# A change to a kernel

A Trainium2 kernel in Tile for eight cores. Each change is traced through the code before it is run; then its result is given, and at the end why.

## The inputs

From the reference program:

~~~python
D_MODEL = 1024
BATCH = 1
SEQ = 512
DEPTH = 1
CHUNK = 64
EPS = 1e-6
NEG_INF = -1e30
CONV_CH = 512
CONV_K = 31
N_Q_HEADS = 8
N_KV_HEADS = 2
HEAD_DIM = 64
Q_GROUP = N_Q_HEADS // N_KV_HEADS
ATTN_WIDTH = N_Q_HEADS * HEAD_DIM
KV_WIDTH = N_KV_HEADS * HEAD_DIM
WINDOW = 128
WINDOW_CHUNKS = WINDOW // CHUNK
BAND = WINDOW_CHUNKS * CHUNK
N_BRANCH = 2
OFF_CONV = 0
OFF_Q = OFF_CONV + 2 * CONV_CH
OFF_K = OFF_Q + ATTN_WIDTH
OFF_V = OFF_K + KV_WIDTH
OFF_GATE = OFF_V + KV_WIDTH
IN_COLS = OFF_GATE + N_BRANCH * D_MODEL
PEER_HEADS = 8
PEER_NKEYS = 128
PEER_N = PEER_NKEYS * PEER_NKEYS
PEER_QDIM = 256
PEER_HALF = PEER_QDIM // 2
PEER_TOPK = 16
PEER_BLOCK = 128
N_MOD = 6
kernel_name = "hybrid_conv_swa_peer_block"
_drawn_inputs = setup_float32
def setup_float32(seed: int = 0) -> dict:
    key = jax.random.key(0)
    ks = jax.random.split(key, 24)
    f32 = jnp.float32
    nrm = lambda k, shape, sc: jax.random.normal(k, shape, f32) * sc
    return {
        "x": nrm(ks[0], (BATCH, SEQ, D_MODEL), 1.0),
        "c": nrm(ks[1], (BATCH, D_MODEL), 1.0),
        "w_ada": nrm(ks[2], (DEPTH, D_MODEL, N_MOD * D_MODEL), D_MODEL ** -0.5),
        "b_ada": nrm(ks[3], (DEPTH, N_MOD * D_MODEL), 0.02),
        "g_norm1": 1.0 + nrm(ks[4], (DEPTH, D_MODEL), 0.02),
        "w_in": nrm(ks[5], (DEPTH, D_MODEL, IN_COLS), D_MODEL ** -0.5),
        "w_dw": nrm(ks[6], (DEPTH, CONV_K, CONV_CH), CONV_K ** -0.5),
        "b_dw": nrm(ks[7], (DEPTH, CONV_CH), 0.02),
        "ln_g": 1.0 + nrm(ks[8], (DEPTH, CONV_CH), 0.02),
        "ln_b": nrm(ks[9], (DEPTH, CONV_CH), 0.02),
        "w_conv_out": nrm(ks[10], (DEPTH, CONV_CH, D_MODEL), CONV_CH ** -0.5),
        "w_attn_out": nrm(ks[11], (DEPTH, ATTN_WIDTH, D_MODEL), ATTN_WIDTH ** -0.5),
        "attn_sinks": nrm(ks[12], (DEPTH, N_Q_HEADS), 0.5),
        "w_out": nrm(ks[13], (DEPTH, D_MODEL, D_MODEL), D_MODEL ** -0.5),
        "g_norm2": 1.0 + nrm(ks[14], (DEPTH, D_MODEL), 0.02),
        "w_pq": nrm(ks[15], (DEPTH, D_MODEL, PEER_HEADS * PEER_QDIM), D_MODEL ** -0.5),
        "sub_keys": nrm(ks[16], (DEPTH, PEER_HEADS, 2, PEER_NKEYS, PEER_HALF), PEER_HALF ** -0.5),
        "peer_u": nrm(ks[17], (DEPTH, PEER_N, D_MODEL), D_MODEL ** -0.5),
        "peer_v": nrm(ks[18], (DEPTH, PEER_N, D_MODEL), PEER_TOPK ** -0.5),
        "g_final": 1.0 + nrm(ks[19], (D_MODEL,), 0.02),
    }
def setup_float32(seed=0):
    import zlib
    import numpy as np
    out = dict(_drawn_inputs(seed))
    spreads = {}
    factors = {'b_ada': 2.745,
     'g_norm1': 5.462,
     'b_dw': 6.081,
     'ln_g': 27.589,
     'ln_b': 27.118,
     'attn_sinks': 8.0,
     'g_norm2': 16.569,
     'g_final': 7.839}
    for name, (base, spread) in spreads.items():
        noise = np.random.default_rng([zlib.crc32(name.encode()), seed]).standard_normal(out[name].shape)
        drawn = base * np.exp(spread * noise) if base else spread * noise
        out[name] = jnp.asarray(drawn.astype(out[name].dtype))
    for name, factor in factors.items():
        out[name] = (out[name] * factor).astype(out[name].dtype)
    return out
def setup_inputs():
    return {k: jnp.asarray(v).astype(jnp.bfloat16) for k, v in setup_float32(0).items()}
~~~

## The kernel

This version passes the check below. Parts that the changes do not touch are left out, as marked.

~~~python
import math
import numpy as np
import concourse.bass as bass
from concourse import mybir
BF = mybir.dt.bfloat16
F32 = mybir.dt.float32
I32 = mybir.dt.int32
ALU = mybir.AluOpType
ACT = mybir.ActivationFunctionType
AX = mybir.AxisListType
GROUPS = [list(range(8))]
CORES = ("core_a", "core_b", "hbm")
EPS = 1e-6
def input_shard_spec():
    return {
        "w_dw": (None, None, CORES),
        "b_dw": (None, CORES),
        "attn_sinks": (None, CORES),
        "w_pq": (None, None, CORES),
        "sub_keys": (None, CORES, None, None, None),
        "peer_u": (None, CORES, None),
        "peer_v": (None, CORES, None),
    }
def _core_table():
    q = np.arange(64)[:, None]
    j = np.arange(128)[None, :]
    dist = np.abs(q + 64 - j).astype(np.float32)
    out = np.zeros((8, 128, 256), np.float32)
    for h in range(8):
        b = -(2.0 ** (-(h + 1))) * dist
        first = b.copy()
        first[:, :64] = -1e30
        out[h, :64, 0:128], out[h, 64:, 0:128] = first, b
        out[h, :64, 128:256], out[h, 64:, 128:256] = b, b
    return out
def _parity_table():
    out = np.zeros((8, 128, 3), np.float32)
    for h in range(8):
        out[h, :, h % 2] = 1.0
    out[:, :64, 2], out[:, 64:, 2] = 1.0, 0.5
    return out
def kernel(tc, ins, outs):
    nc = tc.nc
    pid = nc.partition_id()
    V, S, T, P, SY = nc.vector, nc.scalar, nc.tensor, nc.gpsimd, nc.sync
    table = nc.inline_tensor(_core_table(), name="core_table")
    ptable = nc.inline_tensor(_parity_table(), name="parity_table")
    from contextlib import ExitStack
    with ExitStack() as st:
        sb = st.enter_context(tc.sbuf_pool(name="sb", bufs=1))
        ps = st.enter_context(tc.psum_pool(name="ps", bufs=1))
        cur = [sb]
        def tl(shape, dt, name, tag=None, bufs=None, pool=None):
            kw = {}
            if tag:
                kw["tag"] = tag
            if bufs:
                kw["bufs"] = bufs
            return (pool or cur[0]).tile(shape, dt, name=name, **kw)
        def mmt(name, shape=(128, 512), dt=F32):
            return ps.tile(list(shape), dt, name=name, tag="mm", bufs=2)
        def hht(name, shape=(128, 512), dt=F32):
            return ps.tile(list(shape), dt, name=name, tag="hh", bufs=3)
        def trt(name, shape=(128, 1024), dt=BF):
            return ps.tile(list(shape), dt, name=name, tag="tr", bufs=2)
        def smt(name, shape, dt=F32):
            return ps.tile(list(shape), dt, name=name, tag="sm", bufs=1)
        def bc(ap, shape):
            return ap.broadcast_to(shape)
        RS2 = (1.87663075, -1.25215872, 0.37552815)
        RS3 = (2.18937037, -2.19182603, 1.31553906, -0.31308415)
        def rsqrt(name, xx, shape, co=RS2, fill=lambda: None):
            yy = tl(shape, I32, name + "_y", tag="rq_y" + str(shape[1]))
            V.tensor_scalar(yy[:], xx.bitcast(I32), -0.5, float(0x5F3759DF), ALU.mult, ALU.add)
            yf = yy[:].bitcast(F32)
            uu = tl(shape, F32, name + "_u", tag="rq_u" + str(shape[1]))
            ww = tl(shape, F32, name + "_w", tag="rq_w" + str(shape[1]))
            n = len(co) - 1
            A = math.copysign(abs(co[n]) ** (1 / n), co[n])
            fill()
            V.scalar_tensor_tensor(uu[:], yf, A, yf, ALU.mult, ALU.mult)
            fill()
            V.tensor_tensor(uu[:], uu[:], xx, ALU.mult)
            w = uu
            for i in range(n - 1, 0, -1):
                fill()
                V.scalar_tensor_tensor(ww[:], w[:], co[i] / A ** i, uu[:], ALU.add, ALU.mult)
                w = ww
            fill()
            V.scalar_tensor_tensor(yf, w[:], co[0], yf, ALU.add, ALU.mult)
            return yf
        def after(inst, *befores):
            for b in befores:
                tc.add_manual_dep(inst.ins, b.ins.name,
                                  mybir.DependencyInfo(mybir.DependencyClass.Sync, mybir.DependencyReason.DATA),
                                  reason="load order")
            return inst
        bulk = []
        def load(out, in_, depth=4):
            d = SY.dma_start(out=out, in_=in_)
            if len(bulk) >= depth:
                after(d, bulk[-depth])
            bulk.append(d)
            return d
        def exchange(dst, src, pat, kind):
            with tc.collective(replica_groups=GROUPS, shared_outs=[dst], sems=1) as cc:
                inc = cc.remote_dma_broadcast_einops(dst, src, remote_sem=cc.sems[0], **{kind: pat})
                cc.wait_inc(cc.sems[0], inc, acquire=[dst])
        def alltoall(dst, src):
            exchange(dst, src, "R p S f -> S p R f", "rearrange")
        def allgather(dst, src):
            return exchange(dst, src, "R p f -> S p R f", "repeat")
# ... lines 113 to 133 left out
        iota8 = tl([128, 128, 8], BF, "iota8")
        ident = tl([128, 128], BF, "ident")
        on512 = tl([128, 128], BF, "on512")
        on1024 = tl([128, 128], BF, "on1024")
        eps1 = tl([1, 128], BF, "eps1")
        ones1 = tl([1, 128], BF, "ones1")
        iota_i = tl([128, 128], I32, "iota_i")
        iota_b = tl([128, 128], BF, "iota_b")
        iota16 = tl([128, 16, 16], BF, "iota16")
        SEG = [(0, 1, 16), (1, 1, 8), (2, 2, 5), (4, 4, 3), (8, 8, 1)]
        NS = sum(n * m for _, n, m in SEG)
        pos_i = tl([128, NS], I32, "pos_i")
        early = tc.sbuf_pool(name="early", bufs=1)
        cur[0] = early.__enter__()
        manual = st.enter_context(ExitStack())
        ET = mybir.EngineType
        manual.enter_context(tc.manual_schedule(engines={ET.PE, ET.Activation, ET.DVE, ET.SP, ET.Pool}))
        ident_f = tl([128, 128], F32, "ident_f")
        P.memset(ident_f[:], 0.0)
        P.affine_select(out=ident_f[:], in_=ident_f[:], compare_op=ALU.not_equal, fill=1.0, base=0,
                        pattern=[[-1, 128]], channel_multiplier=1)
        P.iota(iota_i[:], pattern=[[1, 128]], base=0, channel_multiplier=0)
        o = 0
        for a0, na, nb in SEG:
            P.iota(pos_i[:, o:o + na * nb].rearrange("p (a b) -> p a b", a=na), pattern=[[16, na], [1, nb]],
                   base=a0 * 16, channel_multiplier=0)
            o += na * nb
        rows2 = tl([32, 128], BF, "rows2")
        wz = tl([128, 512], BF, "wz", tag="za")
        V.memset(wz[:], 0.0)
        ones_b = tl([128, 128], BF, "ones_b")
        V.memset(ones_b[:], 1.0)
        V.memset(rows2[:], 0.0)
        bz = tl([128, 5], F32, "bz")
        V.memset(bz[:], 0.0)
        V.memset(on512[:], 1.0 / 512)
        V.memset(on1024[:], 1.0 / 1024)
        V.memset(eps1[:], EPS)
        V.memset(ones1[:], 1.0)
        V.tensor_copy(ident[:], ident_f[:])
        id2 = tl([128, 64], BF, "id2")
        V.tensor_tensor(id2[:], ident_f[:, 0:64], ident_f[:, 64:128], ALU.add)
        V.tensor_copy(iota_b[:], iota_i[:])
        V.tensor_copy(iota8[:], bc(iota_b[:].unsqueeze(2), [128, 128, 8]))
        V.tensor_copy(iota16[:], bc(iota_b[:, 0:16].unsqueeze(2), [128, 16, 16]))
        kT = tl([64, 576], F32, "kT")
        P.memset(kT[:, 0:64], 0.0)
        vT = tl([64, 576], BF, "vT")
        P.memset(vT[:, 0:64], 0.0)
        up = tl([128, 272], BF, "up")
        P.memset(up[:], 0.0)
        rowc = tl([8, 128], BF, "rowc")
        rowb = tl([6, 128], BF, "rowb")
        rows = tl([24, 128], BF, "rows")
        warm = tl([1, 128], F32, "warm")
        x = tl([128, 4, 1024], BF, "x", tag="e1")
        xr = ins["x"][0].rearrange("(t p) d -> p t d", p=128)
        S.dma_start(out=rowc[:], in_=ins["c"][0].rearrange("(k p) -> k p", p=128))
        for i in range(2):
            SY.dma_start(out=x[:, i], in_=xr[:, i])
        S.activation(warm[:], ones1[:], ACT.Tanh)
        bar = ins["b_ada"][0]
        cc1 = tc.collective(replica_groups=GROUPS, shared_outs=[mod1[:]], sems=1)
        col1 = cc1.__enter__()
        P.dma_start(out=rows[0:8], in_=ins["g_norm1"][0].rearrange("(k p) -> k p", p=128))
        P.dma_start(out=rows2[0:15], in_=ins["w_dw"][0][0:30].rearrange("(i two) c -> i (two c)", two=2))
        P.dma_start(out=rows2[15:16, 0:64], in_=ins["w_dw"][0][30:31])
        P.dma_start(out=rows2[17:32], in_=ins["w_dw"][0][1:31].rearrange("(i two) c -> i (two c)", two=2))
        P.dma_start(out=rows2[16:17, 64:128], in_=ins["w_dw"][0][0:1])
        P.dma_start(out=ptab[:], in_=ptable[bass.ds(pid, 1)].rearrange("o p j -> (o p) j"))
        wada = tl([128, 8, 256], BF, "wada")
        wr = ins["w_ada"][0].rearrange("(k p) n -> p k n", p=128)
        for i in range(2):
            SY.dma_start(out=wada[:, 4 * i:4 * i + 4], in_=wr[:, 4 * i:4 * i + 4, bass.ds(pid * 256, 256)])
        SY.dma_start(out=rowb[0:2], in_=bar[bass.ds(pid * 256, 256)].rearrange("(k p) -> k p", p=128))
        for i in (2, 3):
            SY.dma_start(out=x[:, i], in_=xr[:, i])
        idle = hht("idle")
        def keep_warm(n):
            for _ in range(n):
                T.matmul(idle[:], ones_b[:], wz[:], start=True, stop=True)
        keep_warm(6)
        tp = trt("tp_rows", (128, 64))
        T.transpose(tp[:, 0:8], rowc[:], ident[0:8, 0:8])
        V.tensor_copy(vca[:, 0:8], tp[:, 0:8])
        cT, bada = vca[:, 0:8], vca[:, 8:14]
        g1v, g2v, gfv = vec[:, 0:8], vec[:, 8:16], vec[:, 16:24]
        th = tl([128, 8], F32, "th")
        S.activation(th[:], cT, ACT.Tanh, scale=0.5)
        V.tensor_scalar(th[:], th[:], 0.5, 0.5, ALU.mult, ALU.add)
        cond = tl([128, 8], F32, "cond")
# ... lines 225 to 227 left out
        V.tensor_tensor(cc2[:, :, 1], cond[:], cc2[:, :, 0], ALU.subtract)
        xT = tl([128, 8, 512], BF, "xT", tag="e3")
        ssq = tl([128, 4], F32, "ssq")
        junk = tl([128, 1024], BF, "junk", tag="b5")
        tpxs = {}
        def xt_pe(t):
            tpx = tpxs[t] = trt("tpx")
            for k in range(8):
                T.transpose(tpx[:, k * 128:(k + 1) * 128], x[:, t, k * 128:(k + 1) * 128], ident[:])
            S.activation(junk[:], x[:, t], ACT.Square, accum_out=ssq[:, t:t + 1])
        def xt_dve(t):
            V.tensor_copy(xT[:, :, t * 128:(t + 1) * 128], tpxs[t][:].rearrange("p (k c) -> p k c", k=8))
        def modulation(w, n, b0, dst, tag, send=True):
            mps = mod_pe(w, n, tag)
            return mod_dve(mps, n, b0, dst, tag, send)
        def mod_pe(w, n, tag):
            mps = smt("mod_ps" + tag, (128, n, 2))
            for m in range(n):
                for k in range(8):
                    T.matmul(mps[:, m, :], w[:, k, m * 128:(m + 1) * 128], cc2[:, k, :], start=(k == 0), stop=(k == 7))
            return mps
        def mod_dve(mps, n, b0, dst, tag, send):
            own = tl([128, n], F32, "modo" + tag) if send else dst
            V.tensor_tensor(own[:], mps[:, :, 0], bada[:, b0:b0 + n], ALU.add)
            last = V.tensor_tensor(own[:], own[:], mps[:, :, 1], ALU.add)
            if send:
                inc = col1.remote_dma_broadcast_einops(dst, own[:], remote_sem=col1.sems[0], repeat="R p f -> S p R f")
                col1.wait_inc(col1.sems[0], inc, acquire=[dst])
                cc1.__exit__(None, None, None)
            return last
        xt_pe(0)
# ... lines 259 to 262 left out
        tpg = smt("tp_g", (128, 64), BF)
        T.transpose(tpg[:, 0:2], rowb[0:2], ident[0:2, 0:2])
        V.tensor_copy(vca[:, 8:10], tpg[:, 0:2])
        mod_own = modulation(wada, 2, 0, mod1[:], "1")
        xt_pe(2)
        xt_dve(2)
        tpb = smt("tp_b", (128, 64), BF)
        T.transpose(tpb[:, 0:8], rows[0:8], ident[0:8, 0:8])
        gate = V.tensor_copy(vec[:, 0:8], tpb[:, 0:8])
        xt_pe(3)
        xt_dve(3)
        win = tl([128, 8, 576], BF, "win", tag="e2")
        W = ins["w_in"][0].rearrange("(k p) n -> p k n", p=128)
        kv = pid // 4
        pieces = [(128, 64, pid * 64), (192, 64, pid * 64 + 512), (0, 64, pid * 64 + 1024), (64, 64, kv * 64 + 1536),
                  (512, 64, kv * 64 + 1664), (256, 256, pid * 256 + 1792)]
        for i in range(6):
            d0, n, off = pieces[i]
            ld = SY.dma_start(out=win[:, :, d0:d0 + n], in_=W[:, :, bass.ds(off, n)])
            if i == 2:
                after(ld, mod_own)
# ... lines 284 to 290 left out
        wada2 = tl([128, 8, 512], BF, "wada2", tag="e1")
        small = [lambda: SY.dma_start(out=rows3[0:4], in_=ins["ln_g"][0].rearrange("(k p) -> k p", p=128)),
                 lambda: SY.dma_start(out=rows3[4:8], in_=ins["ln_b"][0].rearrange("(k p) -> k p", p=128)),
                 lambda: SY.dma_start(out=rows3[8:9, 0:64], in_=ins["b_dw"][:, :]),
                 lambda: SY.dma_start(out=rows3[8:9, 64:128], in_=ins["b_dw"][:, :]),
                 lambda: SY.dma_start(out=tab[:], in_=table[bass.ds(pid, 1)].rearrange("o p j -> (o p) j")),
                 lambda: SY.dma_start(out=sink[:], in_=ins["attn_sinks"][:, :].broadcast_to([128, 1])),
                 lambda: SY.dma_start(out=rowb[2:6], in_=bar[bass.ds(pid * 512 + 2048, 512)].rearrange("(k p) -> k p", p=128)),
                 lambda: SY.dma_start(out=keys[:], in_=ins["sub_keys"][0][0].rearrange("s n d -> n s d")),
                 lambda: SY.dma_start(out=rows[8:16], in_=ins["g_norm2"][0].rearrange("(k p) -> k p", p=128)),
                 lambda: SY.dma_start(out=rows[16:24], in_=ins["g_final"].rearrange("(k p) -> k p", p=128))]
        def next_small():
            if small:
                small.pop(0)()
# ... lines 305 to 318 left out
        V.scalar_tensor_tensor(G1[:], sc1, 1.0, g1v, ALU.add, ALU.mult)
        wg = tl([128, 8, 576], BF, "wg", tag="e0")
        wlo = tl([128, 8, 128], BF, "wlo")
        ms = tl([128, 4], F32, "ms")
        filler = [lambda k=k: V.tensor_scalar(wg[:, k, 128:256], win[:, k, 128:256], G1[:, k:k + 1], None, ALU.mult) for k in range(3, 8)]
        keep_warm(2)
        wd = tl([128, 2, 16], BF, "wd")
        dwm = tl([128, 16, 2, 64], BF, "dwm")
        def dwm_tt(e, i0, n):
            for a in range(2):
                e.tensor_tensor(dwm[:, i0:i0 + n, a], bc(id2[:].unsqueeze(1), [128, n, 64]),
                                bc(wd[:, a, i0:i0 + n].unsqueeze(2), [128, n, 64]), ALU.mult)
        def fill():
            if filler:
                filler.pop(0)()
        def scale_s(o0, ks):
            for k in ks:
                S.activation(wg[:, k, o0:o0 + 128], win[:, k, o0:o0 + 128], ACT.Copy, scale=G1[:, k:k + 1])
        scale_s(128, range(3))
        scale_s(0, range(8))
        fill()
        V.tensor_scalar(ms[:], ssq[:], 1.0 / 1024, EPS, ALU.mult, ALU.add)
        rst = rsqrt("rst", ms[:], [128, 4], RS3, fill)
        while filler:
            fill()
        S1 = tl([128, 8, 2], BF, "S1")
        V.tensor_copy(S1[:, :, 0], sh1)
        V.tensor_tensor(S1[:, :, 1], sh1, S1[:, :, 0], ALU.subtract)
        rhl = tl([128, 2, 4], F32, "rhl")
        rhb = tl([128, 4], BF, "rhb")
        V.tensor_copy(rhb[:], rst)
        V.tensor_copy(rhl[:, 0], rhb[:])
        V.tensor_tensor(rhl[:, 1], rst, rhl[:, 0], ALU.subtract)
        dg = tl([128, 2, 4, 128], BF, "dg", tag="b3")
        for t in range(4):
            V.tensor_scalar(dg[:, 0, t], ident[:], rhl[:, 0, t:t + 1], None, ALU.mult)
        for t in range(4):
            V.tensor_scalar(dg[:, 1, t], ident[:], rhl[:, 1, t:t + 1], None, ALU.mult)
        wlt = tl([128, 4, 128], F32, "wlt", tag="b4")
        for a in range(2):
            ks = slice(4 * a, 4 * a + 4)
            P.tensor_tensor(wlt[:], win[:, ks, 0:128], bc(G1[:, ks].unsqueeze(2), [128, 4, 128]), ALU.mult)
            P.tensor_tensor(wlo[:, ks], wlt[:], wg[:, ks, 0:128], ALU.subtract)
        MB = [(0, 128), (128, 128), (256, 128), (384, 128), (512, 64)]
        bps = {}
        def zmm(m, z=None, ks=range(8), w=None, first=True, last=True):
            o0, n = MB[m]
            first, last = first and z is None, last and 7 in ks
            z = z or mmt("z%d" % m)
            for k in ks:
                T.matmul(z[:n], wg[:, k, o0:o0 + n] if w is None else w[:, k], xT[:, k, :],
                         start=(k == ks[0] and first), stop=(k == ks[-1] and last))
            return z
        def zsum(m):
            o0, n = MB[m]
            b = bps[m] = smt("bz%d" % m, (128, 2))
            for k in range(8):
                T.matmul(b[:n], win[:, k, o0:o0 + n], S1[:, k], start=(k == 0), stop=(k == 7))
        def zbias(m):
            n, b = MB[m][1], bps[m]
            sc = {0: 1.0, 4: 1.0, 1: ptab[:, 2:3], 2: 0.5, 3: 0.5}[m]
            V.tensor_scalar(bz[:n, m:m + 1], b[:n, 0:1], b[:n, 1:2], sc, ALU.add, ALU.mult)
        zc = zmm(1, ks=(3, 0, 4, 1, 5, 2, 6, 7))
        zsum(1)
        tpw = trt("tp_w", (128, 64))
        T.transpose(tpw[:, 32:64], rows2[:], ident[0:32, 0:32])
        zbias(1)
        V.tensor_scalar(wd[:].rearrange("p a i -> p (a i)"), tpw[:, 32:64], 0.5, None, ALU.mult)
        dwm_tt(P, 8, 8)
        for o0, n in ((512, 64), (384, 128)):
            P.tensor_tensor(wg[:, :, o0:o0 + n], win[:, :, o0:o0 + n], bc(G1[:].unsqueeze(2), [128, 8, n]), ALU.mult)
        dwm_tt(V, 0, 4)
        zq = zmm(0, ks=range(4), last=False)
        rbp = hht("rbp")
        for a in range(2):
            T.matmul(rbp[:], ones_b[:], dg[:, a].rearrange("p t c -> p (t c)"), start=(a == 0), stop=(a == 1))
        rb = tl([128, 512], F32, "rb")
        zcs = tl([128, 512], F32, "zcs", tag="zcs")
        S.copy(zcs[:], zc[:])
        zmm(0, z=zq, ks=range(4, 8), last=False)
        zmm(0, z=zq, w=wlo, first=False)
        zt = tl([128, 512], F32, "zt", tag="b5")
        V.tensor_tensor(zt[:], zcs[:], rbp[:], ALU.mult)
        S.copy(rb[:], rbp[:])
        zb = tl([64, 512], BF, "zb", tag="b6")
        S.activation(zb[:], zt[64:128], ACT.Tanh, bias=bz[64:128, 1:2], scale=0.5)
        za = tl([64, 512], BF, "za", tag="za")
        V.tensor_scalar(za[:], zt[0:64], bz[0:64, 1:2], None, ALU.add)
        for a in range(2):
            V.scalar_tensor_tensor(up[64 * a:64 * a + 64, 15:271], zb[:, a::2], 1.0, za[:, a::2], ALU.add, ALU.mult)
        dwm_tt(V, 4, 4)
        yp = hht("yp", (128, 256))
        def taps(r):
            for i in r:
                T.matmul(yp[:], dwm[:, i].rearrange("p a c -> p (a c)"), up[:, i:i + 256], start=(i == 0), stop=(i == 15))
        zsum(0)
        tp3 = trt("tp_rows3", (128, 64))
        T.transpose(tp3[:, 0:9], rows3[:], ident[0:9, 0:9])
        taps(range(16))
        zbias(0)
        scale_s(256, range(8))
        qk = tl([128, 512], F32, "qk", tag="b4")
        V.tensor_tensor(qk[:], zq[:], rb[:], ALU.mult)
        qT = tl([64, 512], F32, "qT")
        V.tensor_scalar(qT[:], qk[0:64], bz[0:64, 0:1], 0.125, ALU.add, ALU.mult)
        bdw = tl([128, 1], F32, "bdw")
        V.tensor_scalar(lnv[:, 0:8], tp3[:, 0:8], 0.5, None, ALU.mult)
        V.tensor_copy(bdw[:], tp3[:, 8:9])
        S.activation(kT[:, 64:], qk[64:128], ACT.Identity, bias=bz[64:128, 0:1])
        sy = tl([64, 8, 64], BF, "sy")
        for a in range(2):
            sent = S.activation(sy[:].rearrange("p s (t two) -> p (s t) two", two=2)[:, :, a], yp[64 * a:64 * a + 64],
                                ACT.Identity, bias=bdw[64 * a:64 * a + 64])
        alltoall(ryy[:], sy[:])
        sp = hht("sp", (128, 4, 128))
        for c in range(8):
            h0 = 64 * (c % 2)
            T.matmul(sp[h0:h0 + 64, c // 2, :], qT[:, 64 * c:64 * c + 64], kT[:, 64 * c:64 * c + 128], start=True, stop=True)
        s = tl([128, 4, 128], F32, "s", tag="b3")
        bias = tab[:, 0:256].rearrange("p (v j) -> p v j", v=2)
        V.tensor_tensor(s[:, 0], sp[:, 0], bias[:, 0], ALU.add)
        V.tensor_tensor(s[:, 1:4], sp[:, 1:4], bc(bias[:, 1:2], [128, 3, 128]), ALU.add)
        nm = tl([128, 4], F32, "nm")
        V.tensor_reduce(nm[:], s[:], AX.X, ALU.max)
        sinkf = tl([128, 1], F32, "sinkf")
        V.tensor_copy(sinkf[:], sink[:])
        V.tensor_scalar(nm[:], nm[:], sinkf[:], -1.0, ALU.max, ALU.mult)
        den = tl([128, 4], F32, "den")
        es = tl([128, 4], F32, "es")
        def exps(r):
            for i in r:
                S.activation(s[:, i], s[:, i], ACT.Exp, bias=nm[:, i:i + 1], accum_out=den[:, i:i + 1])
        def ut(n=1, eng="s"):
            for _ in range(n):
                i = ut.i
                ut.i += 1
                tpu = hht("tpu", (128, 1024), BF)
                for k in range(8):
                    T.transpose(tpu[:, k * 128:(k + 1) * 128], ust[i // 8][:, i % 8, k * 128:(k + 1) * 128], ident[:])
                def evac(i=i, tpu=tpu):
                    (S.copy if eng == "s" else V.tensor_copy)(uT[:, :, i * 128:(i + 1) * 128], tpu[:].rearrange("p (k e) -> p k e", k=8))
                if eng == "d":
                    later.append(evac)
                else:
                    evac()
        ut.i = 0
        later = []
        ut(1)
        zv = zmm(4, ks=range(4))
        exps(range(2))
        for i in range(1, 4):
            after(load(wco[:, 1, i], wcr[1][:, i], 3), sent)
        for i in range(8):
            load(wout[:, i], wor[:, i], 3)
            if i in (5, 6):
                load(ust[0][:, i - 2], ur[:, i - 2], 3)
        misc = [tl([128, 512], F32, "misc%d" % i, tag=t) for i, t in enumerate(("b5", "zcs", "b4"))]
        def meansq(name, src, on, n, w=64):
            p = smt(name, (128, w))
            for r in range(n):
                T.matmul(p[:], on[:], src[:, r], start=(r == 0), stop=False)
            T.matmul(p[:], eps1[:], ones1[:, 0:w], start=False, stop=True)
            return p
        sg = tl([128, 8, 2, 64], BF, "sg")
        def gate_mult(g):
            V.tensor_tensor(misc[1 + g][:], zg[g][:], rb[:], ALU.mult)
        def gate_tanh(g):
            return S.activation(sg[:, :, g, :], misc[1 + g][:].rearrange("p (s t) -> p s t", s=8), ACT.Tanh, bias=bz[:, 2 + g:3 + g], scale=0.5)
        mup = smt("mup", (128, 64))
        for r in range(8):
            T.matmul(mup[:], on512[0:64], ryy[:, r], start=(r == 0), stop=(r == 7))
        zmm(4, z=zv, ks=range(4, 8))
        zsum(4)
        d = tl([128, 4, 64], F32, "d")
        for a in range(2):
            V.tensor_tensor(d[64 * a:64 * a + 64], ryy[:, a::2], bc(mup[0:64].unsqueeze(1), [64, 4, 64]), ALU.subtract)
        dsq = tl([128, 4, 64], BF, "dsq")
        S.activation(dsq[:], d[:], ACT.Square)
        exps(range(2, 4))
        S.activation(es[:], nm[:], ACT.Exp, bias=sinkf[:])
        dl = tl([128, 4, 64], F32, "dl")
        V.tensor_tensor(dl[:], d[:], bc(lnv[:, 0:4].unsqueeze(2), [128, 4, 64]), ALU.mult)
        zbias(4)
        V.tensor_tensor(misc[0][0:64], zv[0:64], rb[0:64], ALU.mult)
        ut(1)
        vap = meansq("vap", dsq, on512, 4)
        var = tl([128, 64], F32, "var")
        V.tensor_copy(var[:], vap[:])
        zg = {}
        zg[0] = zmm(2, ks=range(2))
        ut(1)
        vn = tl([128, 8, 64], BF, "vn")
        pb = tl([128, 4, 128], BF, "pb")
        filler += [lambda: V.tensor_scalar(vT[:, 64:], misc[0][0:64], bz[0:64, 4:5], None, ALU.add),
                   lambda: V.tensor_tensor(den[:], den[:], es[:], ALU.add),
                   lambda: V.reciprocal(den[:], den[:]),
                   lambda: V.tensor_tensor(pb[:], s[:], bc(den[:].unsqueeze(2), [128, 4, 128]), ALU.mult)]
        lr = rsqrt("lr", var[:], [128, 64], fill=fill)
        tpvs = []
        for a in range(2):
            tpv = trt("tpv", (128, 4, 64))
            tpvs.append(tpv)
            for c in range(4):
                T.transpose(tpv[:, c], vT[:, 256 * a + 64 * c:256 * a + 64 * c + 128], ident[0:64, 0:64])
        for a in range(2):
            S.copy(vn[:, 4 * a:4 * a + 4], tpvs[a][:])
        zmm(2, z=zg[0], ks=range(2, 8))
        zsum(2)
        V.tensor_tensor(d[:], dl[:], bc(lr.unsqueeze(1), [128, 4, 64]), ALU.mult)
        V.tensor_tensor(d[:], d[:], bc(lnv[:, 4:8].unsqueeze(2), [128, 4, 64]), ALU.add)
        tpp = trt("tpp", (128, 4, 128))
        for i in range(4):
            T.transpose(tpp[:, i], pb[:, i], ident[:])
        pT = tl([128, 4, 128], BF, "pT")
        S.copy(pT[:], tpp[:])
        zbias(2)
        gate_mult(0)
        zg[1] = zmm(3, ks=range(2))
        zsum(3)
        op = hht("op", (64, 512))
        for c in range(8):
            T.matmul(op[:, 64 * c:64 * c + 64], vn[:, c], pT[:, c // 2, 64 * (c % 2):64 * (c % 2) + 64],
                     start=True, stop=True)
        zmm(3, z=zg[1], ks=range(2, 8))
        lt = tl([128, 4, 64], F32, "lt")
        sy2 = tl([128, 4, 64], BF, "sy2")
        so = tl([64, 8, 64], BF, "so")
        rgs = [rg[:, :, 64 * g:64 * g + 64] for g in range(2)]
        own2 = tl([128, 4], F32, "own2")
        dsts = [ryo[:], rgs[0], rgs[1], mod2[:]]
        with tc.collective(replica_groups=GROUPS, shared_outs=dsts, sems=4) as cc:
            def send(j, src, **pat):
                return cc.remote_dma_broadcast_einops(dsts[j], src, remote_sem=cc.sems[j], **pat)
            a2a = dict(rearrange="R p S f -> S p R f")
            S.activation(lt[:], d[:], ACT.Tanh)
            S.copy(so[:].rearrange("p s t -> p (s t)"), op[:])
            incs = [send(0, so[:], **a2a)]
            sent = gate_tanh(0)
            incs.append(send(1, sg[:, :, 0], **a2a))
            V.scalar_tensor_tensor(sy2[:], lt[:], 1.0, d[:], ALU.add, ALU.mult)
            zbias(3)
            gate_mult(1)
            sent = gate_tanh(1)
            for i in range(5, 11):
                after(load(ust[i // 8][:, i % 8], ur[:, i], 3), sent)
            load(wpq[:, 0:4], wqr[:, 0:4], 3)
            load(wpq[:, 4:8], wqr[:, 4:8], 3)
            incs.append(send(2, sg[:, :, 1], **a2a))
            bap = mmt("bap", (128, 8, 64))
            for m in range(8):
                for r in range(4):
                    T.matmul(bap[:, m], wco[:, 0, r, m * 128:(m + 1) * 128], sy2[:, r], start=(r == 0), stop=(r == 3))
            for j in range(2):
                cc.wait_inc(cc.sems[j], incs[j], acquire=[dsts[j]])
            o4 = tl([128, 4, 64], BF, "o4")
            for a in range(2):
                V.tensor_copy(o4[64 * a:64 * a + 64], ryo[:, a::2])
            bbp = mmt("bbp", (128, 8, 64))
            for m in range(8):
                for r in range(4):
                    T.matmul(bbp[:, m], wco[:, 1, r, m * 128:(m + 1) * 128], o4[:, r], start=(r == 0), stop=(r == 3))
            t1 = tl([128, 4, 64], F32, "t1", tag="b5")
            t2 = tl([128, 4, 64], F32, "t2", tag="b3")
            mg = tl([128, 8, 64], BF, "mg", tag="b6")
            tpr = trt("tp_rowb", (128, 64))
            T.transpose(tpr[:, 0:6], rowb[:], ident[0:6, 0:6])
            mps = mod_pe(wada2, 4, "2")
            for g in range(2):
# ... lines 587 to 589 left out
                if g:
                    mod_dve(mps, 4, 2, own2[:], "2", False)
                V.scalar_tensor_tensor(t2[:], rgs[g][:, 4:8], 1.0, bbp[:, g::2], ALU.add, ALU.mult)
                if g == 0:
                    V.tensor_copy(vca[:, 10:14], tpr[:, 2:6])
                V.tensor_tensor(mg[:, g::2], t1[:], t2[:], ALU.add)
            incs.append(send(3, own2[:], repeat="R p f -> S p R f"))
            cc.wait_inc(cc.sems[3], incs[3], acquire=[dsts[3]])
        V.tensor_copy(xoT[:], xT[:, :, bass.ds(pid * 64, 64)])
        ut(2)
        tpk = trt("tpk", (128, 2, 128))
        for a in range(2):
            T.transpose(tpk[:, a], keys[:, a], ident[:])
        tpb2 = trt("tp_g2", (128, 64))
        T.transpose(tpb2[:, 0:24], rows[:], ident[0:24, 0:24])
        half = [slice(0, 4), slice(4, 8)]
        V.tensor_copy(vec[:, 8:24], tpb2[:, 8:24])
        V.scalar_tensor_tensor(G2[:], sc2, 1.0, g2v, ALU.add, ALU.mult)
        V.tensor_scalar(ga1h[:], ga1, 0.5, None, ALU.mult)
        HP = [(0, 3), (3, 3), (6, 2)]
        mops = [f("mop", (128, n, 64)) for f, (m0, n) in zip((mmt, mmt, hht), HP)]
        for mo, (m0, n) in zip(mops, HP):
            for m in range(n):
                for k in (0, 2, 4, 6, 1, 3, 5, 7):
                    T.matmul(mo[:, m], wout[:, k, (m0 + m) * 128:(m0 + m + 1) * 128], mg[:, k], start=(k == 0), stop=(k == 7))
        S.copy(kTo[:], tpk[:])
        early.__exit__(None, None, None)
        cur[0] = st.enter_context(tc.sbuf_pool(name="late", bufs=1, reuse_waits="tile"))
        h = tl([128, 8, 64], F32, "h")
# ... lines 619 to 630 left out
        quart = [slice(2 * a, 2 * a + 2) for a in range(4)]
        dsts = [n2a[:, :, ks].rearrange("p r k t -> p r (k t)") for ks in quart]
        dsts.append(kT16[:].rearrange("p (r s) n -> p r (s n)", r=8))
        with tc.collective(replica_groups=GROUPS, shared_outs=dsts, sems=5) as cc:
            incs = []
            def gather(src):
                j = len(incs)
                incs.append(cc.remote_dma_broadcast_einops(dsts[j], src, remote_sem=cc.sems[j], repeat="R p f -> S p R f"))
            for ks in quart:
                V.tensor_tensor(hn[:, ks], hn[:, ks], bc(hr.unsqueeze(1), [128, 2, 64]), ALU.mult)
                last = V.tensor_tensor(n2[:, ks], hn[:, ks], bc(sh2[:, ks].unsqueeze(2), [128, 2, 64]), ALU.add)
                gather(n2[:, ks].rearrange("p k t -> p (k t)"))
            gather(kTo[:].rearrange("p s n -> p (s n)"))
            for a in range(5):
# ... lines 645 to 651 left out
        def hidden(*tiles):
            for i in tiles:
                if i > 0 and ut.i < 16:
                    ut(1)
                hp = hht("hp")
                for k in range(8):
                    T.matmul(hp[:], uT[:, k, i * 128:(i + 1) * 128], n2a[:, :, k, :], start=(k == 0), stop=(k == 7))
                S.activation(gel[:, i], hp[:], ACT.Gelu)
        qps = [mmt("qp") for c in range(2)]
        for a in range(4):
            for c in range(2):
                for k in range(2 * a, 2 * a + 2):
                    T.matmul(qps[c][:], wpq[:, k, c * 128:(c + 1) * 128], n2a[:, :, k, :], start=(k == 0), stop=(k == 7))
        for c in range(2):
            qp = qps[c]
            (V.tensor_copy if c else S.copy)(qs[:, :, c, :], qp[:].rearrange("p (s t) -> p s t", s=8))
        qb = tl([128, 8, 2, 64], BF, "qb")
        alltoall(qb[:].rearrange("p h c t -> p h (c t)"), qs[:].rearrange("p s c t -> p s (c t)"))
# ... lines 670 to 672 left out
        for i in range(2):
            scp = mmt("scp", (128, 4, 128))
            for g in range(4):
                for h2 in range(2):
                    hd, hf = h2 * 4 + i * 2 + g // 2, g % 2
                    first = T.matmul(scp[h2 * 64:h2 * 64 + 64, g], qb[:, hd, hf], kT16[:, hd * 2 + hf], start=True, stop=True)
            V.scalar_tensor_tensor(key[:, 4 * i:4 * i + 4], scp[:].bitcast(I32), -128, bc(iota_i[:].unsqueeze(1), [128, 4, 128]),
                                   ALU.bitwise_and, ALU.bitwise_or)
        vs = [tl([128, 8, 1024], BF, "v%d" % i, tag="L%d" % i, pool=sb) for i in range(2)]
        vr = ins["peer_v"][0].rearrange("(i p) d -> p i d", p=128)
        for i in range(16):
            after(load(vs[i // 8][:, i % 8], vr[:, i]), first)
        keyf = key[:].bitcast(F32)
        key2 = tl([128, 8, 128], F32, "key2", tag="asnd1")
        vv = tl([128, 8, 16], F32, "vv")
        def top16(dst, src, tmp, n):
            for g0 in range(0, n, 2):
                for g in (g0, g0 + 1):
                    V.max(dst[:, g, 0:8], src[:, g])
                for g in (g0, g0 + 1):
                    V.match_replace(tmp[:, g], dst[:, g, 0:8], src[:, g], -3e38)
                for g in (g0, g0 + 1):
                    V.max(dst[:, g, 8:16], tmp[:, g])
        top16(vv, keyf, key2, 8)
        vq = vv[:].rearrange("p (h q) k -> p h q k", q=2)
        idi = tl([128, 8, 16], I32, "idi")
        V.tensor_scalar(idi[:], vv[:].bitcast(I32), 127, None, ALU.bitwise_and)
        hidden(2, 3)
        idx = tl([128, 8, 16, 16], BF, "idx", tag="fa", bufs=2)
# ... lines 702 to 721 left out
        V.tensor_scalar(pa[:, :, 0], best[:].bitcast(I32), 4, 15, ALU.logical_shift_right, ALU.bitwise_and)
        V.tensor_scalar(pa[:, :, 1], best[:].bitcast(I32), 15, None, ALU.bitwise_and)
        pab = tl([128, 8, 16], BF, "pab")
        V.tensor_copy(pab[:], pa[:].rearrange("p h q k -> p (h q) k"))
# ... lines 726 to 738 left out
        hidden(6, 7, 8)
        tpq = trt("tpq", (128, 3, 64))
        for q in range(3):
            for h2 in range(2):
                a = h2 * 64
                T.transpose(tpq[a:a + 64, q], pk[a:a + 64, q], ident[a:a + 64, a:a + 64])
        pkT = tl([128, 3, 64], BF, "pkT")
        V.tensor_copy(pkT[:], tpq[:])
        arxb = tl([128, 8 * 16 * 64], BF, "arxb", tag="L3", pool=sb)
        ACH = [(0, 32), (32, 16), (48, 16)]
        CH = [(0, 32), (32, 20), (52, 12)]
        arx = [arxb[:, 128 * t0:128 * (t0 + n)].rearrange("p (r i t) -> p r i t", r=8, i=16) for t0, n in ACH]
        for c, (c0, cn) in enumerate(ACH):
            asnd = tl([128, 8, 16, cn], BF, "asnd%d" % c, tag="asnd%d" % c)
            asv = asnd[:].rearrange("p s i t -> p (s i) t")
            for g in range(cn // 8):
# ... lines 755 to 757 left out
                def pbc(q):
                    return bc(pkT[:, q, t0:t0 + 8].unsqueeze(1), [128, 128, 8])
# ... lines 760 to 764 left out
                for q4 in range(2):
                    ap_ = (hht if t0 == 40 else mmt)("aps", (128, 4, 128))
                    for tt in range(4):
                        T.matmul(ap_[:, tt], oj[:, :, q4 * 4 + tt], oi[:, :, q4 * 4 + tt], start=True, stop=True)
                    S.copy(asv[:, :, g * 8 + q4 * 4:g * 8 + q4 * 4 + 4], ap_[:].rearrange("p t i -> p i t"))
            alltoall(arx[c].rearrange("p r i t -> p r (i t)"), asnd[:].rearrange("p s i t -> p s (i t)"))
        h2 = tl([128, 8, 64], F32, "h2")
# ... lines 772 to 774 left out
        def tk(c):
            return slice(CH[c][0], CH[c][0] + CH[c][1])
        def gate_experts(c):
            for i in range(16):
                g4 = gelt[:, i, :, ACH[c][0]:sum(ACH[c])]
                V.tensor_tensor(g4, g4, arx[c][:, :, i, :], ALU.mult)
        def project(c, d0, n, between={}, send=True, orx=None):
            cn = CH[c][1]
            osnd = tl([128, 8, n * cn], BF, "osnd", tag="osnd", bufs=2)
# ... lines 784 to 796 left out
            return c, d0, n, orx, osnd
        def combine(c, d0, n, orx, last=False):
            cn = CH[c][1]
            dbs = slice(d0, d0 + n)
            if last:
                osum = mmt("osp", (128, n * cn))
                for r in range(8):
                    T.matmul(osum[:], ident[:], orx[:, r], start=(r == 0), stop=(r == 7))
            else:
                osum = tl([128, n * cn], F32, "osum%d" % (n * cn))
                V.tensor_reduce(osum[:], orx[:].rearrange("p r x -> p x r"), AX.X, ALU.add)
            V.tensor_tensor(h2[:, dbs, tk(c)], osum[:].rearrange("p (d t) -> p d t", d=n), h[:, dbs, tk(c)], ALU.add)
            hc = h2[:, dbs, tk(c)]
            if c == 2:
                hc = bc(hc.unsqueeze(3), [128, n, cn, REP])
                V.tensor_tensor(fsd[:, dbs], hc, hc, ALU.mult)
            else:
                V.tensor_tensor(fsq[:, dbs, tk(c)], hc, hc, ALU.mult)
        fbs = {}
        BW = [2, 2, 4]
        REP = 8 // BW[2]
        NL = REP * CH[2][1]
        fsd = tl([128, 8, CH[2][1], REP], BF, "fsd")
        def normalize(c, fsp=None):
            cn = CH[c][1]
            fsp = fsp or meansq("fsp", fsq[:, :, tk(c)], on1024, 8, cn)
            fo = tl([128, 8, cn], F32, "fo%d" % cn, bufs=2)
            V.tensor_tensor(fo[:], h2[:, :, tk(c)], bc(gfv.unsqueeze(2), [128, 8, cn]), ALU.mult)
            fr = rsqrt("fr%d" % c, fsp[:], [128, cn])
            bw = BW[c]
            fbs[c] = tl([128, bw, cn, 8 // bw], BF, "fb%d" % cn, bufs=2)
            V.tensor_tensor(fbs[c][:].rearrange("p b t k -> p k b t"), fo[:].rearrange("p (k b) t -> p k b t", b=bw),
                            bc(fr.unsqueeze(1).unsqueeze(1), [128, 8 // bw, bw, cn]), ALU.mult)
        def rows_of(c):
            cn, bw = CH[c][1], BW[c]
            np_ = 8 // bw * cn
            if c == 2:
                halves = []
                for g in range(2):
                    tpf = trt("tpf", (128, 2, 128))
                    for b in range(2):
                        T.transpose(tpf[0:np_, b], fbs[c][:, 2 * g + b].rearrange("p t k -> p (t k)"), ident[:])
                    fs = tl([128, 256], BF, "fs2", bufs=2)
                    fa = tl([128, 8, 256], BF, "fa2", bufs=2)
# ... lines 841 to 853 left out
        def rows_out(c):
            v = outs[0][0].rearrange("(r t) (k c) -> t k r c", r=8, k=8 // BW[c])[tk(c)]
            return v.rearrange("t k r c -> (t k) r c")
        def write(c, fa):
            SY.dma_start(out=rows_out(c), in_=fa)
        def exchange2(c, fa, fs, orx, osnd):
            with tc.collective(replica_groups=GROUPS, shared_outs=[fa, orx[:]], sems=2) as cc:
                i0 = cc.remote_dma_broadcast_einops(fa, fs, remote_sem=cc.sems[0], repeat="R p f -> S p R f")
                i1 = cc.remote_dma_broadcast_einops(orx[:], osnd[:], remote_sem=cc.sems[1], rearrange="R p S f -> S p R f")
                cc.wait_inc(cc.sems[0], i0, acquire=[fa])
                cc.wait_inc(cc.sems[1], i1, acquire=[orx[:]])
# ... lines 865 to 867 left out
        def take_rows(c):
            rows[c] = rows_of(c)
# ... lines 870 to 890 left out
        def squares(r):
            for i in r:
                T.matmul(fsp2[:], fsd[:, i].rearrange("p t a -> p (t a)"), on1024[:, 0:1], start=False, stop=(i == 7))
# ... lines 894 to 911 left out
~~~

## The check

Each version is built for the chip and then run in the instruction-level simulator with its race detector on. The run must end, and the outputs must be finite and agree with the reference within bounds. A version can fail by a data race, a semaphore race, a deadlock, NaN or inf, wrong values, a read of memory that it has not written, or a refusal by the build. The simulator fills memory that was never written with NaN and refuses most reads of bytes that still belong to an earlier tile. Tile gives a tile its slot at its first write; tiles of one tag take their slots in the order in which the code first writes them, while other ready work may be reordered; a deadlock over slots is found when the kernel is built. The race detector takes semaphore waits and drains, with what follows from them, as order. Queue order serves between TensorE's matmuls and transposes, except in the row-tile case below; on another engine it does not order a compute instruction's write after an earlier compute instruction's read, whatever the distance. It also counts as data races, when nothing orders them, two engines on one PSUM bank and 32-partition quadrant, reads included; two matmuls from different row tiles of one tiling mode into one bank and quadrant; and two Pool instructions in which different Q7 cores both read or both write the same 16 partitions, the cores being counted from each operand's start partition. A wait on an engine's compute instruction covers its earlier compute instructions. Most reads of SBUF or PSUM bytes last written under another tensor's name are refused, padding included.

## Change 1, to the kernel above

~~~diff
--- before.py
+++ after.py
@@ -30,8 +30,8 @@
         b = -(2.0 ** (-(h + 1))) * dist
         first = b.copy()
         first[:, :64] = -1e30
-        out[h, :64, 0:128], out[h, 64:, 0:128] = first, b
-        out[h, :64, 128:256], out[h, 64:, 128:256] = b, b
+        out[h, :64, 0:128], out[h, 64:, 0:128] = np.roll(first, 64, 1), b
+        out[h, :64, 128:256], out[h, 64:, 128:256] = np.roll(b, 64, 1), b
     return out
 def _parity_table():
     out = np.zeros((8, 128, 3), np.float32)
@@ -178,8 +178,8 @@
         V.tensor_copy(iota16[:], bc(iota_b[:, 0:16].unsqueeze(2), [128, 16, 16]))
         kT = tl([64, 576], F32, "kT")
         P.memset(kT[:, 0:64], 0.0)
-        vT = tl([64, 576], BF, "vT")
-        P.memset(vT[:, 0:64], 0.0)
+        ones2 = tl([2, 128], F32, "ones2")
+        P.memset(ones2[:], 1.0)
         up = tl([128, 272], BF, "up")
         P.memset(up[:], 0.0)
         rowc = tl([8, 128], BF, "rowc")
@@ -432,12 +432,21 @@
         alltoall(ryy[:], sy[:])
         sp = hht("sp", (128, 4, 128))
         for c in range(8):
-            h0 = 64 * (c % 2)
-            T.matmul(sp[h0:h0 + 64, c // 2, :], qT[:, 64 * c:64 * c + 64], kT[:, 64 * c:64 * c + 128], start=True, stop=True)
+            q, kw = qT[:, 64 * c:64 * c + 64], kT[:, 64 * c:64 * c + 128]
+            if c % 2:
+                T.matmul(sp[64:128, c // 2, :], q, kw, start=True, stop=True)
+            else:
+                T.matmul(sp[0:64, c // 2, 0:64], q, kw[:, 64:128], start=True, stop=True)
+                T.matmul(sp[0:64, c // 2, 64:128], q, kw[:, 0:64], start=True, stop=True)
+        zv = mmt("zv", (128, 6, 64))
+        for k in range(8):
+            T.matmul(zv[0:2, 5], S1[:, k], win[:, k, 512:576], start=(k == 0), stop=(k == 7))
         s = tl([128, 4, 128], F32, "s", tag="b3")
         bias = tab[:, 0:256].rearrange("p (v j) -> p v j", v=2)
         V.tensor_tensor(s[:, 0], sp[:, 0], bias[:, 0], ALU.add)
         V.tensor_tensor(s[:, 1:4], sp[:, 1:4], bc(bias[:, 1:2], [128, 3, 128]), ALU.add)
+        bvs = tl([2, 64], F32, "bvs")
+        V.tensor_copy(bvs[:], zv[0:2, 5])
         nm = tl([128, 4], F32, "nm")
         V.tensor_reduce(nm[:], s[:], AX.X, ALU.max)
         sinkf = tl([128, 1], F32, "sinkf")
@@ -464,7 +473,10 @@
         ut.i = 0
         later = []
         ut(1)
-        zv = zmm(4, ks=range(4))
+        for t in range(4):
+            for k in range(8):
+                T.matmul(zv[:, t], xT[:, k, 128 * t:128 * t + 128], wg[:, k, 512:576], start=(k == 0), stop=(k == 7))
+        T.matmul(zv[:, 4], ones2[:], bvs[:], start=True, stop=True)
         exps(range(2))
         for i in range(1, 4):
             after(load(wco[:, 1, i], wcr[1][:, i], 3), sent)
@@ -487,19 +499,20 @@
         mup = smt("mup", (128, 64))
         for r in range(8):
             T.matmul(mup[:], on512[0:64], ryy[:, r], start=(r == 0), stop=(r == 7))
-        zmm(4, z=zv, ks=range(4, 8))
-        zsum(4)
         d = tl([128, 4, 64], F32, "d")
         for a in range(2):
             V.tensor_tensor(d[64 * a:64 * a + 64], ryy[:, a::2], bc(mup[0:64].unsqueeze(1), [64, 4, 64]), ALU.subtract)
+        brow = tl([128, 64], F32, "brow")
+        S.copy(brow[:], zv[:, 4])
         dsq = tl([128, 4, 64], BF, "dsq")
         S.activation(dsq[:], d[:], ACT.Square)
         exps(range(2, 4))
         S.activation(es[:], nm[:], ACT.Exp, bias=sinkf[:])
         dl = tl([128, 4, 64], F32, "dl")
         V.tensor_tensor(dl[:], d[:], bc(lnv[:, 0:4].unsqueeze(2), [128, 4, 64]), ALU.mult)
-        zbias(4)
-        V.tensor_tensor(misc[0][0:64], zv[0:64], rb[0:64], ALU.mult)
+        vt = tl([128, 4, 64], BF, "vt")
+        for t in range(4):
+            V.scalar_tensor_tensor(vt[:, t], zv[:, t], rst[:, t:t + 1], brow[:], ALU.mult, ALU.add)
         ut(1)
         vap = meansq("vap", dsq, on512, 4)
         var = tl([128, 64], F32, "var")
@@ -507,21 +520,11 @@
         zg = {}
         zg[0] = zmm(2, ks=range(2))
         ut(1)
-        vn = tl([128, 8, 64], BF, "vn")
         pb = tl([128, 4, 128], BF, "pb")
-        filler += [lambda: V.tensor_scalar(vT[:, 64:], misc[0][0:64], bz[0:64, 4:5], None, ALU.add),
-                   lambda: V.tensor_tensor(den[:], den[:], es[:], ALU.add),
+        filler += [lambda: V.tensor_tensor(den[:], den[:], es[:], ALU.add),
                    lambda: V.reciprocal(den[:], den[:]),
                    lambda: V.tensor_tensor(pb[:], s[:], bc(den[:].unsqueeze(2), [128, 4, 128]), ALU.mult)]
         lr = rsqrt("lr", var[:], [128, 64], fill=fill)
-        tpvs = []
-        for a in range(2):
-            tpv = trt("tpv", (128, 4, 64))
-            tpvs.append(tpv)
-            for c in range(4):
-                T.transpose(tpv[:, c], vT[:, 256 * a + 64 * c:256 * a + 64 * c + 128], ident[0:64, 0:64])
-        for a in range(2):
-            S.copy(vn[:, 4 * a:4 * a + 4], tpvs[a][:])
         zmm(2, z=zg[0], ks=range(2, 8))
         zsum(2)
         V.tensor_tensor(d[:], dl[:], bc(lr.unsqueeze(1), [128, 4, 64]), ALU.mult)
@@ -537,8 +540,13 @@
         zsum(3)
         op = hht("op", (64, 512))
         for c in range(8):
-            T.matmul(op[:, 64 * c:64 * c + 64], vn[:, c], pT[:, c // 2, 64 * (c % 2):64 * (c % 2) + 64],
-                     start=True, stop=True)
+            o, p = op[:, 64 * c:64 * c + 64], pT[:, c // 2, 64 * (c % 2):64 * (c % 2) + 64]
+            if c % 2:
+                T.matmul(o, vt[:, c // 2], p, start=True, stop=True)
+            else:
+                T.matmul(o, vt[0:64, c // 2], p[0:64], start=True, stop=(c == 0))
+                if c:
+                    T.matmul(o, vt[64:128, c // 2 - 1], p[64:128], start=False, stop=True)
         zmm(3, z=zg[1], ks=range(2, 8))
         lt = tl([128, 4, 64], F32, "lt")
         sy2 = tl([128, 4, 64], BF, "sy2")
~~~

### Trace

1. The diff, in order.
   - `_core_table`: rows 0:64 of both variants are rolled by 64 columns.
   - `vT` [64,576] and its memset go; `ones2` [2,128] F32 comes, set to 1.0 by Pool.
   - Scores: even chunks write `sp[0:64, c//2]` in two 64-column matmuls; odd chunks are unchanged.
   - `zv` becomes an "mm" tile (128,6,64); `zv[0:2,5]` receives the shift product, and DVE copies it to `bvs` [2,64].
   - `zmm(4)` is replaced by token-major matmuls into `zv[:,0..3]`, plus `ones2`×`bvs` into `zv[:,4]`.
   - `zsum(4)`, `zbias(4)` and the write of `misc[0]` go; `brow` (ScalarE copy) and `vt` [128,4,64] BF (DVE) come.
   - `vn`, the two `tpv` tiles, their eight transposes and two copies go.
   - The `op` loop uses `vt`; even chunks above 0 use two accumulating matmuls.

2. Table and score columns. For even c the window `kw` holds chunk c-1 in columns 0:64 and chunk c in 64:128. The new code puts `kw[:,64:128]` in `sp` columns 0:64, so the own chunk comes first. `np.roll(b, 64, 1)` moves old columns 64:128 to 0:64, the same order. For c=0, `first[:, :64] = -1e30` rolls to columns 64:128, where the product with the zeroed `kT[:,0:64]` lands. Softmax sums and maxima do not depend on column order. The indices agree.

3. `sp` bank. Its size is 4·128·4 = 2048 bytes, one bank. Every matmul is start and stop and nothing accumulates, so cleared written-bits lose nothing. For c=0, columns 0:64 then 64:128 on partitions 0:64; c=1 fills partitions 64:128; c=6 and c=7 do the same in block 3. All operands start at partition 0 with K=64, so there is a single row tile. Every byte that DVE reads is written.

4. The `zv` bank. 6·64·4 = 1536 bytes fit one 2 KiB bank. `zv[0:2,5]` comes from `S1[:,k]` [128,2] stationary and `win` [128,64] moving, K=128, eight steps. Does the later `start=True` of `zv[:,0]` destroy it? It clears bits over the bank, not data, and the group at column block 5 has finished. The groups t=0..3 run one after another, eight matmuls each, and never overlap. `zv[:,4]` is one single-shot matmul, F32 by F32, with K=2. No group is open when another starts.

5. Engines meeting on that bank. DVE reads `zv[0:2,5]` into `bvs` before TensorE writes `zv[:,0]`; ScalarE reads `zv[:,4]` and DVE reads `zv[:,0..3]`. These are different engines on one bank within one tensor, a pair for which Tile orders accesses by bank. `vt` reads `brow`, so the first DVE read follows the ScalarE copy by data as well. The last matmul's wait on `bvs` is ordinary data dependence. Closed by the tile tracking on `zv`.

6. Slots and cycles. "mm" has two slots: `zc`, `zq`, then `zv` in the slot of `zc`, released by `S.copy(zcs[:], zc[:])`. `zg[0]` takes the slot of `zq`, last read by the `qk` multiply. `zg[1]` takes the slot of `zv`, whose last reads are the `vt` writes, earlier in DVE order and ahead of `gate_mult(0)`. On "sm", `vap` now follows `mup`, read by the `d` subtractions. On DVE, `bvs` needs only TensorE work that stands before the softmax. Each wait points backwards in program order.

7. The value arithmetic. `rst` is [128,4] with token 128t+p, matching the stationary `xT[:, k, 128*t:...]`. `rst` lives in tag "rq_y4"; the other printed `rsqrt` shapes have 64 or `cn` columns, not 4. `ones2` times `bvs` adds the high and low shift rows, the bias that `zbias(4)` formed with scale 1.0. The `vt` instruction has one PSUM tensor, one SBUF tensor and one [128,1] scalar, within the one-PSUM-input rule that the Trainium skill's PSUM page states. `ones2` is written by the Pool memset and `bvs` whole by DVE. `misc[0]` is never written in the printed lines, so it takes no slot and nothing printed reads it.

8. The `op` loop by index. Odd c=1: `vt[:,0]` holds chunks 0 and 1, and the unrolled `p` rows hold chunks 0 and 1. Even c=2: `vt[0:64,1]` is chunk 2 against `p[0:64]`, own chunk; `vt[64:128,0]` is chunk 1 against `p[64:128]`, previous chunk. c=6 uses tiles 3 and 2. For c=0 the dropped half has zero weight. The second matmul has `start=False` on columns whose bits the first just set, so it would add. Values are right if the two execute in order.

9. Are those two ordered? For c=2:
   `T.matmul(o, vt[0:64, c // 2], p[0:64], start=True, stop=(c == 0))`
   `T.matmul(o, vt[64:128, c // 2 - 1], p[64:128], start=False, stop=True)`
   Both operands of the first start at partition 0 with K=64; both of the second start at partition 64 with K=64. The Trainium skill, TensorE page, takes the row tile from the operands' start partition: rows 0:64 and rows 64:128 of the array, in one 64-row mode. The output `o` is `op[:, 128:192]`, partitions 0:64, for both: the same bank and the same two quadrants, indeed the same words. The Trainium skill's PSUM page says different row tiles may not access one bank at the same time, and that software must synchronize them.

10. Is there any wait between the pair? They stand next to each other on the TensorE queue. No other engine reads `op` until `S.copy(so...)` after the loop, so no semaphore round trip lies between. Tile gives two TensorE instructions queue order only, and that does not serve across row tiles. The inputs `vt` and `pT` are finished before either starts, so their waits add nothing. The same pair recurs at c=4 and c=6: three such pairs, present on every schedule. The full-K matmuls at odd c are no separator within a pair.

11. Other row-tile neighbours. The existing `tpq` transposes use row tiles 0 and 64 but write partitions 0:64 and 64:128, different quadrants. `ones2`×`bvs` has K=2, another mode from its K=128 neighbours, and writes other columns than theirs. Neither resembles step 9.

12. Weighing. Layout, bias, slots and bank order hold on paper. The one fault is the pair of half-height matmuls from row tiles 0 and 64 accumulating into one bank and quadrant without a wait, met first at c=2 and independent of timing. The forecast is a data race, reported as a PSUM conflict on `op`.

Verdict before the run: it fails with a data race (chance of passing: 5 in 100).

### Result

The version failed with a data race.

~~~text
concourse.bass_interp.WorkerRaceCondition: Worker process crashed during simulation: 1 (exit code 1), 2 (exit code 1), 3 (exit code 1), 4 (exit code 1), 5 (exit code 1), 6 (exit code 1), 7 (exit code 1), 8 (exit code 1)
Worker 1 raised bass_rust.PsumBankConflict: PSUM bank conflict (core 0): PE WRITE(op_704) and the earlier PE WRITE(op_704) both use PSUM bank 2, partitions 0-31, and nothing orders them: the earlier instruction is PE instruction #473 and engine PE is only synchronized with PE instructions through #447. PSUM collision: two Tensor Engine matmuls from different row tiles (stationary operands at SBUF partitions 0 and 64, tiling mode 64x64) write the same PSUM bank quadrant (partitions 0-63 and 0-63) without ordering. The PE array runs different row tiles of one tiling mode concurrently; on trn2 th [cut]
Prior Instruction I-707 :  PE Matmult out=[dt.float32@op_704_set+128:[[512, 64], [1, 64]]] in=[dt.bfloat16@pT_688_set+128:[[512, 64], [1, 64]], dt.bfloat16@vt_618_set+64:[[256, 64], [1, 64]]] start_tensor_calc=True stop_tensor_calc=False tile_size=(64, 64) tile_position=(0, 0) ldweights=False  layer=timed_kernel
Current Instruction I-708 :  PE Matmult out=[dt.float32@op_704_set+128:[[512, 64], [1, 64]]] in=[dt.bfloat16@pT_688_set+32896:[[512, 64], [1, 64]], dt.bfloat16@vt_618_set+16384:[[256, 64], [1, 64]]] start_tensor_calc=False stop_tensor_calc=True tile_size=(64, 64) tile_position=(64, 0) ldweights=False  layer=timed_kernel
Prior Instruction Traceback:
File "kernel.py", line 547, in kernel
T.matmul(o, vt[0:64, c // 2], p[0:64], start=True, stop=(c == 0))
Current Instruction Traceback:
File "kernel.py", line 549, in kernel
~~~

## Trying a fix

Step 9 found this fault. I-707 and I-708 are the c=2 pair on op_704: column offset 128, tile positions (0, 0) and (64, 0), tiling mode 64x64; PE is synchronized only through #447, the earlier write being #473. A repair must remove the split contraction at c=2, 4 and 6.

~~~diff
--- before.py
+++ after.py
@@ -514,4 +514,7 @@
         for t in range(4):
             V.scalar_tensor_tensor(vt[:, t], zv[:, t], rst[:, t:t + 1], brow[:], ALU.mult, ALU.add)
+        vev = tl([128, 3, 64], BF, "vev")
+        V.tensor_copy(vev[0:64], vt[0:64, 1:4])
+        V.tensor_copy(vev[64:128], vt[64:128, 0:3])
         ut(1)
         vap = meansq("vap", dsq, on512, 4)
@@ -544,8 +547,8 @@
             if c % 2:
                 T.matmul(o, vt[:, c // 2], p, start=True, stop=True)
+            elif c:
+                T.matmul(o, vev[:, c // 2 - 1], p, start=True, stop=True)
             else:
-                T.matmul(o, vt[0:64, c // 2], p[0:64], start=True, stop=(c == 0))
-                if c:
-                    T.matmul(o, vt[64:128, c // 2 - 1], p[64:128], start=False, stop=True)
+                T.matmul(o, vt[0:64, 0], p[0:64], start=True, stop=True)
         zmm(3, z=zg[1], ks=range(2, 8))
         lt = tl([128, 4, 64], F32, "lt")
~~~

Each even chunk above 0 becomes one K=128 matmul: `vev` block c//2-1 holds chunk c in rows 0:64 and chunk c-1 in rows 64:128, matching the rolled `p`. No row tile 64 writes `op` any more. `vev` adds 384 bytes per partition, less than `vT` and `vn` freed beyond the change's additions. Both copies keep their partitions and fill `vev`. The remaining risk is a fault later in the run, which the crash hid, or a wrong value. Chance of passing: 88 in 100.

The patched version passed the check.

The run confirms that the conflict is gone and that the build and the values hold; the patched version was not run on a chip. The patch cures the fault and keeps the change apart from the paired half-height matmuls, at the cost of two DVE copies and 384 bytes per partition. "A repair must remove the split contraction" is too strong: a real wait or an explicit drain between consecutive half-height matmuls from different row tiles, within each pair and from one pair to the next, or a second bank for the `p[64:128]` products and a later add, would also serve.

## Why change 1 failed

Two matmuls from different row tiles of one tiling mode may not write one PSUM bank and quadrant without a wait between them, and TensorE queue order is no such wait. The rule is the one that step 9 takes from the PSUM page. Before the change, each chunk's product was one K=128 matmul over all rows, so no pair existed.

A chip would be harmed: the same page reports error 1004 from four fp32 columns per matmul upward; these have 64.

The trace in hindsight. The forecast was right, and steps 9 and 10 decided it.

Recounted and right: 2048 bytes for `sp`, 1536 for `zv`, three split pairs. The patched version keeps the rolled table, the `zv` bank and `vt`, so the points of steps 2 to 7 are settled for the simulator.

To carry over. When matmuls from different row tiles of one tiling mode write one PSUM bank and quadrant, as the halves of a split contraction do, check what orders them, whether or not their columns overlap; TensorE queue order does not.
